# A change to a kernel

A Trainium2 kernel in Tile. Each change is traced through the code before it is run; then its result is given, and at the end why.

## The inputs

From the reference program:

~~~python
D_MODEL = 1024
BATCH = 1
SEQ = 2048
DEPTH = 2
DEC_BATCH = 8
DEC_SEQ = 4
PAST_LEN = 2048
PAGE_SIZE = 128
D_MIX = D_MODEL
HEAD_DIM = 64
ATT_WIDTH = D_MIX // 2
ATT_HEADS = ATT_WIDTH // HEAD_DIM
ATT_KV_HEADS = ATT_HEADS // 4
GROUP = ATT_HEADS // ATT_KV_HEADS
KV_WIDTH = ATT_KV_HEADS * HEAD_DIM
WINDOW = 128
ROPE_DIM = HEAD_DIM // 4
ROPE_THETA = 500000.0
DN_DK = 128
DN_DV = 128
DN_WIDTH = D_MIX - ATT_WIDTH
DN_HEADS = DN_WIDTH // DN_DV
DN_CONV_CH = DN_HEADS * (2 * DN_DK + DN_DV)
CONV_W = 4
CHUNK = 64
N_IN = 2 * ATT_WIDTH + 2 * KV_WIDTH + DN_CONV_CH + DN_WIDTH + 2 * DN_HEADS
EPS = 1e-6
kernel_name = 'hybrid_swa_sink_gated_delta_step'
F32 = jnp.float32
_drawn_inputs = setup_inputs
def setup_inputs(seed: int = 0) -> dict:
    key = jax.random.key(seed)
    ks = jax.random.split(key, 20)
    wb = min(WINDOW, PAST_LEN)
    nrm = jax.random.normal
    x_prompt = nrm(ks[0], (BATCH, SEQ, D_MODEL), F32)
    x_sample = nrm(ks[1], (DEC_BATCH, DEC_SEQ, D_MODEL), F32)
    cache_win_k = nrm(ks[2], (DEPTH, DEC_BATCH, wb, ATT_KV_HEADS, HEAD_DIM), F32)
    cache_win_v = nrm(ks[3], (DEPTH, DEC_BATCH, wb, ATT_KV_HEADS, HEAD_DIM), F32)
    state_conv = nrm(ks[4], (DEPTH, DEC_BATCH, CONV_W - 1, DN_CONV_CH), F32)
    state_delta = 0.1 * nrm(ks[5], (DEPTH, DEC_BATCH, DN_HEADS, DN_DK, DN_DV), F32)
    norm_g = 1.0 + 0.02 * nrm(ks[6], (DEPTH, D_MODEL), F32)
    w_in = nrm(ks[7], (DEPTH, D_MODEL, N_IN), F32) * (D_MODEL ** -0.5)
    q_norm_g = 1.0 + 0.02 * nrm(ks[8], (DEPTH, HEAD_DIM), F32)
    k_norm_g = 1.0 + 0.02 * nrm(ks[9], (DEPTH, HEAD_DIM), F32)
    sinks = 0.5 * nrm(ks[10], (DEPTH, ATT_HEADS), F32)
    conv_w = nrm(ks[11], (DEPTH, CONV_W, DN_CONV_CH), F32) * (CONV_W ** -0.5)
    a_log = jnp.log(jax.random.uniform(ks[12], (DEPTH, DN_HEADS), F32, 1.0, 16.0))
    dt = jnp.exp(jax.random.uniform(ks[13], (DEPTH, DN_HEADS), F32, math.log(1e-3), math.log(1e-1)))
    dt_bias = dt + jnp.log(-jnp.expm1(-dt))
    dn_norm_g = 1.0 + 0.02 * nrm(ks[14], (DEPTH, DN_DV), F32)
    w_out = nrm(ks[15], (DEPTH, D_MIX, D_MODEL), F32) * (D_MIX ** -0.5)
    return {'x_prompt': x_prompt, 'x_sample': x_sample, 'cache_win_k': cache_win_k,
            'cache_win_v': cache_win_v, 'state_conv': state_conv, 'state_delta': state_delta,
            'norm_g': norm_g, 'w_in': w_in, 'q_norm_g': q_norm_g, 'k_norm_g': k_norm_g,
            'sinks': sinks, 'conv_w': conv_w, 'a_log': a_log, 'dt_bias': dt_bias,
            'dn_norm_g': dn_norm_g, 'w_out': w_out}
def setup_inputs(seed=0):
    import zlib
    import numpy as np
    out = dict(_drawn_inputs(seed))
    spreads = {}
    factors = {'q_norm_g': 32.147, 'sinks': 200.0, 'dn_norm_g': 5.034}
    for name, (base, spread) in spreads.items():
        noise = np.random.default_rng([zlib.crc32(name.encode()), seed]).standard_normal(out[name].shape)
        drawn = base * np.exp(spread * noise) if base else spread * noise
        out[name] = __import__('jax').numpy.asarray(drawn.astype(out[name].dtype))
    for name, factor in factors.items():
        out[name] = (out[name] * factor).astype(out[name].dtype)
    return out
~~~

## The kernel

This version passes the check below. Parts that the changes do not touch are left out, as marked.

~~~python
from contextlib import ExitStack, nullcontext
from types import SimpleNamespace
import numpy as np
import concourse.bass as bass
import concourse.tile as tile
from concourse import mybir
from concourse._compat import with_exitstack
F32 = mybir.dt.float32
F32R = mybir.dt.float32r
BF16 = mybir.dt.bfloat16
I32 = mybir.dt.int32
AF = mybir.ActivationFunctionType
ALU = mybir.AluOpType
AX = mybir.AxisListType
P = 128
D = 1024
SEQ = 2048
DEPTH = 2
NB_S = 8
LS = 4
TS = NB_S * LS
PAST = 2048
HD = 64
WIN = 128
DC = 1536
EPS = 1e-6
T = 512
NG = SEQ // T
NT = T // P
W0C = 264
NEG = -1.0e30
LOG1P_C = [1.0 / (2 * n + 1) for n in range(8)]
BLOCKS = [(True, 0), (True, 1), (False, 0), (True, 2), (True, 3), (True, 4), (True, 5), (False, 1), (True, 6), (True, 7)]
Z_KQV = (W0C, W0C + 1024, W0C + 1536)
Z_AQ, Z_DG, Z_AG = W0C + 512, W0C + 2048, W0C + 2560
C_ID, C_U, C_SU, C_SL = 0, 128, 256, 384
C_END = 512
W = dict(k1=8, pre0=13, pre1=19, q0=18, q1=27, ir0=20, ir1=((32,) + (27,) * 3), iv0=(36, 31, 31, 31), iv1=(41, 36, 36, 36), att0=24, att1=47,
         qk0=29, qk1=35, sc0=(41,) * 4, sc1=52, sa0=-4, sa1=12, sp0=8, sp1=24, sh=(57, 66, 75, 84), shl=11, sx0=24, sx1=40, wla=4, wraw=3, xn0=2, xn1=8,
         md0=53, md1=55, ma0=45)
R3 = 3 * TS
S_COS, S_SIN, S_U, S_B, S_TRI, S_STR, S_BM = 0, 16, 32, 128, 224, 256, 288
S_END = 296
def _constants():
# ... lines 45 to 50 left out
    tri = np.where(i[:, None] <= i[None, :], 0.0, NEG)
    half = 8
    inv = np.power(np.float32(500000.0), -np.arange(half, dtype=np.float32) / np.float32(half)).astype(np.float32)
    def tables(pos):
        ang = pos.astype(np.float32)[:, None] * inv[None, :]
        co, si = np.cos(ang), np.sin(ang)
        return np.concatenate([co, co], 1), np.concatenate([-si, si], 1)
# ... lines 58 to 89 left out
def run(gen):
    while True:
        try:
            next(gen)
        except StopIteration as e:
            return e.value
class Tasks:
    def __init__(self):
        self.t = []
        self.at = 0
    def add(self, gen, n, s, e):
        self.t.append([gen, n, s, e, 0])
    def step(self):
        self.at += 1
        for x in self.t:
            gen, n, s, e, done = x
            if self.at > s:
                want = n if self.at >= e else n * (self.at - s) // (e - s)
                while x[4] < want:
                    next(gen, None)
                    x[4] += 1
                if self.at >= e:
                    for _ in gen:
                        pass
        self.t = [x for x in self.t if self.at < x[3]]
@with_exitstack
def hybrid_kernel(ctx, tc, a):
    nc = tc.nc
    V, A, G, PE = nc.vector, nc.scalar, nc.gpsimd, nc.tensor
    def pool(name, bufs=1, space=None):
        kw = {} if space is None else {"space": space}
        return ctx.enter_context(tc.tile_pool(name=name, bufs=bufs, **kw))
    cp = pool("cp")
    lp = pool("lp")
    tp_ = pool("tp")
    gp = pool("gp")
    wp = pool("wp")
    wk = pool("wk")
    f4p = pool("f4p")
    f2p = pool("f2p")
    sm = pool("sm", 2)
    dr = pool("dr", 1, bass.MemoryType.DRAM)
    ps_mm = pool("ps_mm", 4, bass.MemoryType.PSUM)
    ps_x = pool("ps_x", 4, bass.MemoryType.PSUM)
    def f4(shape, dt=F32, name="f4"):
        return f4p.tile(shape, dt, tag="f4", name=name, bufs=5)
    def f2(shape, dt=F32, name="f2"):
        return f2p.tile(shape, dt, tag="f2", name=name, bufs=9)
    def g8(shape, name):
        return gp.tile(shape, F32, tag="g8", name=name, bufs=3)
    def mmt(shape):
        return ps_mm.tile(shape, F32, tag="mm", name="mm")
    def xt_(shape):
        return ps_x.tile(shape, F32, tag="x", name="px")
    def smt(shape, nm, bufs=2):
        return sm.tile(shape, F32, tag=nm, name=nm, bufs=bufs)
    dma = nc.sync.dma_start
    cst = cp.tile([P, C_END], F32, name="cst")
    ident = cst[:, C_ID:C_ID + P]
    umat = cst[:, C_U:C_U + P]
    supper, slower = cst[:, C_SU:C_SU + P], cst[:, C_SL:C_SL + P]
    ones = cp.tile([P, P], F32, name="ones")
    identb = cp.tile([P, P], BF16, name="identb")
    tsb = cp.tile([P, P + 16], BF16, name="tsb")
    trib, selb = tsb[:, 0:P], tsb[:, P:]
    cs_s = cp.tile([R3, S_END], F32, name="cs_s")
    sel = cp.tile([P, 2, P], F32, name="sel")
    junk = cp.tile([P, P], BF16, name="junk")
    negc = cp.tile([P, 1], F32, name="negc")
    def rsqrt(out, x):
        n, m = x.shape
        t = sm.tile([P, 16], F32, tag="rs_t", name="rs_t", bufs=2)[:n, :m]
        V.tensor_scalar(t.bitcast(I32), x.bitcast(I32), 1, None, op0=ALU.logical_shift_right)
        V.tensor_scalar(out.bitcast(I32), t.bitcast(I32), -1, 0x5F3759DF, op0=ALU.mult, op1=ALU.add)
        for _ in range(3):
            V.scalar_tensor_tensor(t, out, -0.5, x, op0=ALU.mult, op1=ALU.mult)
            V.tensor_mul(t, t, out)
            V.scalar_tensor_tensor(out, t, 1.5, out, op0=ALU.add, op1=ALU.mult)
    def silu2(out, z, n, m):
        th = f2([P, m], name="th")
        A.activation(th[:n], z, AF.Tanh, scale=0.5)
        V.scalar_tensor_tensor(out, th[:n], 1.0, z, op0=ALU.add, op1=ALU.mult)
    kT = gp.tile([P, 4, (NT + 1) * P], F32R, tag="kT", name="kT", bufs=1)
    y1 = dr.tile([NG, 8, P, T], F32, name="y1")
    ys1 = dr.tile([TS, D], F32, name="ys1")
    def pieces_of(l):
        for k in range(8):
            yield a["w0"][l, :, k:k + 1, :]
        for feat, b in BLOCKS:
            if feat:
                for i in range(4):
                    yield a["wf"][l, b, :, 2 * i:2 * i + 2, :]
            else:
                for k in range(8):
                    yield a["wt"][l, b, :, k:k + 1, :]
        for b in range(2):
            for k in range(8):
                yield a["w_out"][l, b, :, k:k + 1, :]
    def pieces():
        for l in range(DEPTH):
            stash = []
            for gi in range(NG):
                for n, src in enumerate(pieces_of(l)):
                    if gi == 0:
                        kk, m = src.shape[1:]
                        stash.append(dr.tile([P, 2, kk, m], F32, name=f"hl{l}_{n}"))
                    yield src, stash[n], gi == 0
    wsrc = pieces()
    wready = []
    def fetch(first=False):
        while len(wready) < W["wla"]:
            src, half, split = next(wsrc, (None, None, None))
            if src is None:
                break
            kk, m = src.shape[1:]
            with nullcontext() if first else tc.high_priority():
                if split:
                    raw = wp.tile([P, kk, m], F32, tag="raw", name="raw", bufs=W["wraw"])
                    dma(raw, src)
                hl = wp.tile([P, 2, kk, m], F32R, tag="hl", name="hl", bufs=W["wla"] + 1)
                if split:
                    A.copy(hl[:, 0], raw)
                    G.tensor_sub(hl[:, 1], raw, hl[:, 0].bitcast(F32))
                else:
                    dma(hl.bitcast(F32), half)
            wready.append((hl[:, 0], hl[:, 1], (half, hl.bitcast(F32)) if split else None))
    def getw():
        fetch()
        w = wready.pop(0)
        if w[2]:
            dma(*w[2])
        return w
    PASSES = ((0, 0), (0, 1), (1, 0))
    tk = Tasks()
    def layer(l):
        L = SimpleNamespace(l=l)
        def lt(shape, nm, src=None):
            t = lp.tile(shape, F32, tag=nm, name=nm, bufs=1)
            if src is not None:
                dma(t, src)
            return t
        L.x_in, L.xs_in = (a["x_prompt"], a["x_sample"]) if l == 0 else (y1, ys1)
        L.y_out, L.ys_out = (y1, ys1) if l == 0 else (a["y_prompt"], a["y_sample"])
        L.g8 = smt([P, 8], "g8")
        dma(L.g8, a["norm_g"][l])
        yield L
        L.pb = lt([P, 144], "pb", a["pb"][l].partition_broadcast(P))
        L.pc = lt([P, 51], "pc", a["pc"][l])
        L.qkg = L.pb[:, 0:128].rearrange("p (a d) -> p a d", a=2)
        L.sinks, alog, L.dtb = L.pb[:, 128:136], L.pb[:, 136:140], L.pb[:, 140:144]
        L.convw = L.pc[:, 0:48].rearrange("p (a j) -> p a j", j=4)
        L.sink_s, dng, L.gqv = L.pc[:, 48:49], L.pc[:, 49:50], L.pc[:, 50:51]
        L.nsink = lt([P, 8], "nsink")
        V.tensor_scalar(L.nsink, L.sinks, -1.0, None, op0=ALU.mult)
        L.nsink_s = lt([P, 1], "nsink_s")
        V.tensor_scalar(L.nsink_s, L.sink_s, -1.0, None, op0=ALU.mult)
        L.ealog = lt([P, 4], "ealog")
        A.activation(L.ealog, alog, AF.Exp)
        L.dngh = lt([P, 1], "dngh")
        V.tensor_scalar(L.dngh, dng, 0.5, None, op0=ALU.mult)
        L.halo = lt([P, 12, 3], "halo")
        V.memset(L.halo, 0.0)
        L.S = gp.tile([P, 4, P], F32, tag="S", name="S", bufs=2)
        V.memset(L.S, 0.0)
        L.vt = None
        L.zs = dr.tile([TS, 3336], F32, name=f"zs{l}")
        L.xxs = dr.tile([NB_S, 7, DC], F32, name=f"xxs{l}")
        dma(L.xxs[:, 0:3, :], a["state_conv"][l])
        yield
    def x_norm(L, gi, out, first=False):
        xs = []
        for i in range(4):
            x = f4([P, 2, T], name="x")
            dma(x, L.x_in[gi, 2 * i:2 * i + 2].rearrange("k p t -> p k t"))
            xs += [x[:, 0], x[:, 1]]
        yield
        for k in range(8):
            sq = f2([P, T], name="xsq")
            A.activation(sq, xs[k], AF.Square)
            if k == 0:
                acc = sq
            else:
# ... lines 272 to 281 left out
        R = xt_([P, T])
        for tt in range(NT):
            PE.matmul(R[:, tt * P:(tt + 1) * P], rs[:, tt:tt + 1].to_broadcast([P, P]), ident, start=True, stop=True)
        if not first:
            pr, R = R, f2([P, T], name="R")
            A.copy(R, pr)
        out += [xs, R]
        yield
    def x_scale(L, kh, x, out):
        xT = tp_.tile([P, 2, 4, T], F32R, tag="T", name="xT", bufs=2)
        out.append(xT)
        xs, R = x
        for i in range(4):
            k = 4 * kh + i
            V.scalar_tensor_tensor(xs[k], xs[k], L.g8[:, k:k + 1], R, op0=ALU.mult, op1=ALU.mult)
            A.copy(xT[:, 0, i], xs[k])
            V.tensor_sub(xT[:, 1, i], xs[k], xT[:, 0, i].bitcast(F32))
            yield
    def sx_stage(L, out):
        xst = f4([TS, D], name="xst")
        dma(xst, L.xs_in)
        yield
        ss, rs = smt([TS, 1], "sxss"), smt([TS, 1], "sxrs")
        A.activation(f2([TS, D], BF16, name="xsq"), xst, AF.Square, accum_out=ss)
        V.tensor_scalar(ss, ss, 1.0 / D, EPS, op0=ALU.mult, op1=ALU.add)
        rsqrt(rs, ss)
        yield
        V.tensor_scalar(xst, xst, rs, None, op0=ALU.mult)
        yield
        sT = wk.tile([P, 8, 2, TS], F32R, tag="sT", name="sxT", bufs=1)
        pt = xt_([P, 8, TS])
        for k in range(8):
            PE.transpose(pt[:, k, :], xst[:, k * P:(k + 1) * P], ident[:TS, :TS])
        sx = f2([P, 8, TS], name="sx")
        V.tensor_mul(sx, pt, L.g8.unsqueeze(2).to_broadcast([P, 8, TS]))
        A.copy(sT[:, :, 0], sx)
        V.tensor_sub(sT[:, :, 1], sx, sT[:, :, 0].bitcast(F32))
        out.append(sT)
        yield
    def head_norm_rope(x, n, gain, cos, sin):
        _, aa, bb, _ = x.shape
        m = aa * bb
        xf = x.rearrange("p a b d -> p (a b) d")
# ... lines 325 to 331 left out
        V.tensor_mul(xf, xf, r[:n, :m].unsqueeze(2).to_broadcast([n, m, HD]))
        if gain is not None:
            V.tensor_mul(xf, xf, gain[:n].unsqueeze(1).to_broadcast([n, m, HD]))
        tt = f2([P, 2, 16, 16], name="rope")
# ... lines 336 to 366 left out
    def delta_out(po, rq, rq2, gate, on, n):
        m = po.shape[1]
        so = smt([P, 4], "so")[:n, :m]
        for h in range(m):
            A.activation(junk[:n], po[:n, h], AF.Square, accum_out=so[:, h:h + 1])
        V.tensor_mul(so, so, rq2)
        V.tensor_scalar(so, so, EPS, None, op0=ALU.add)
        ro = smt([P, 4], "ro")[:n, :m]
        rsqrt(ro, so)
        V.tensor_mul(ro, ro, rq)
        for h in range(m):
            V.scalar_tensor_tensor(on[:n, h], po[:n, h], ro[:, h:h + 1], gate[:n, h], op0=ALU.mult, op1=ALU.mult)
    def qscale(ss, n, m):
        rq = smt([P, 16], "rq")[:n, :m]
        rsqrt(rq, ss)
        V.tensor_scalar(rq, rq, P ** -0.5, None, op0=ALU.mult)
        rq2 = smt([P, 16], "rq2")[:n, :m]
        V.scalar_tensor_tensor(rq2, rq, 1.0 / P, rq, op0=ALU.mult, op1=ALU.mult)
        return rq, rq2
    def kscale(ss, b2, n, m):
        cc = smt([P, 16], "cc")[:n, :m]
        V.reciprocal(cc, ss)
        V.scalar_tensor_tensor(cc, cc, 0.5, b2, op0=ALU.mult, op1=ALU.mult)
        sqv = smt([P, 16], "sqv")[:n, :m]
        rsqrt(sqv, ss)
        V.scalar_tensor_tensor(sqv, sqv, 0.5, ss, op0=ALU.mult, op1=ALU.mult)
        return cc, sqv
    def block(X, n, kpp, feat, consume, sg=None, every=1):
# ... lines 395 to 398 left out
        for i in range(np_):
            w = getw()
            held.append((i, w))
            if feat or i > 1:
                todo = [(i, w, u) for u in range(na)]
            elif i == 0:
                todo = [(i, w, u) for u in range(na // 2)]
            else:
                todo = [(i, w, u) for u in range(na // 2)] + [x + (u,) for x in held for u in range(na // 2, na)]
            for j, ww_, u in todo:
                us = slice(u * P, (u + 1) * P)
                for kk in range(kpp):
                    k = kpp * j + kk
                    for q, (xh, wh) in enumerate(PASSES):
                        xx, ww = X(k)[:, xh], ww_[wh][:, kk]
                        lhs, rhs = (ww[:, us], xx) if feat else (xx[:, us], ww)
                        PE.matmul(pss[u], lhs, rhs, start=(k == 0 and q == 0), stop=(k == 7 and q == 2))
                if j == np_ - 1:
                    consume(u, pss[u])
            if sg is not None:
                sg.step(w)
            if i % every == every - 1:
                tk.step()
    class SampleProducts:
        def __init__(self, sT, blocks):
            self.gen = self.run(sT, blocks)
            next(self.gen)
        def step(self, piece):
            try:
                self.gen.send(piece)
            except StopIteration:
                pass
        def run(self, sT, blocks):
            w = yield
            for n, kpp, consume in blocks:
                pz = xt_([2 * TS, n])
                for i in range(8 // kpp):
                    for kk in range(kpp):
                        k = kpp * i + kk
                        if k:
                            PE.matmul(pz[0:TS], sT[:, k, 0], w[1][:, kk], start=False, stop=False)
                        PE.matmul(pz, sT[:, k].rearrange("p a b -> p (a b)"), w[0][:, kk], start=(k == 0), stop=(k == 7))
                        if not k:
                            PE.matmul(pz[0:TS], sT[:, k, 0], w[1][:, kk], start=False, stop=False)
                    if i == 8 // kpp - 1:
                        zt = f2([TS, n], name="zt")
                        A.copy(zt, pz[0:TS])
                        V.tensor_add(zt, zt, pz[TS:2 * TS])
                        consume(zt)
                    w = yield
    def sample_projections(L, sT):
        zcol = [0]
        def zstore(zt):
            n = zt.shape[1]
            dma(L.zs[:, zcol[0]:zcol[0] + n], zt)
            zcol[0] += n
        return SampleProducts(sT, [(W0C, 1, zstore)] + [(256, 2, zstore) if feat else (512, 1, zstore) for feat, _ in BLOCKS])
    def group(L, gi, xT, sg):
        l, halo, convw = L.l, L.halo, L.convw
        t0, at0 = gi * T, tk.at
        g = {}
        def add(gen, n, s, e):
            tk.add(gen, n, at0 + s, at0 + e)
        def proj(n, kpp, feat, consume, every=1):
            block(lambda k: xT[k // 4][:, :, k % 4], n, kpp, feat, consume, sg, every)
# ... lines 464 to 477 left out
        NC = NT * 4
        cosq, sinq = smt([P, NT, 16], "cosq", 1), smt([P, NT, 16], "sinq", 1)
        def gain(s, n):
            return L.qkg[:, 1, s:s + n].unsqueeze(1).to_broadcast([P, NT, n])
# ... lines 482 to 484 left out
        def kv_consume(tt, ps):
            A.copy(kall[:, tt], ps[:, 0:128])
            vt = wk.tile([P, P], F32, tag="vt", name="vt", bufs=5)
            V.tensor_copy(vt, ps[:, 128:256])
            V.tensor_copy(g["ba"][:, tt, :], ps[:, 256:264])
            vts.append(vt)
        def k_task():
            head_norm_rope(kall, P, L.qkg[:, 0], cos, sin)
# ... lines 493 to 507 left out
        def gate_task():
# ... lines 509 to 517 left out
            G3 = g["G3"] = sm.tile([P, P], BF16, tag="G3", name="G3", bufs=2)
# ... lines 519 to 528 left out
            GG = smt([P, 2, NC], "GG")
# ... lines 530 to 542 left out
        def q_task(qhs):
# ... lines 544 to 547 left out
            for tt in range(NT):
                q = gp.tile([P, 4, 2, P], F32R, tag="q", name="q", bufs=5)
# ... lines 550 to 553 left out
                for kv in range(2):
                    r, o = (slice(HD * s, HD * s + HD) for s in (kv, 1 - kv))
                    A.copy(q[r, :, kv], pt[r])
                    V.tensor_sub(q[o, :, kv], pt[r], q[r, :, kv].bitcast(F32))
                g["q"].append(q)
                yield
        def att_task():
            g["m0"] = []
            up = supper.bitcast(I32).unsqueeze(1).to_broadcast([P, 2, P])
            def scores(tt, jp, Pt):
                head = gi == 0 and tt == 0
                c0 = P if head else 0
                sps = [xt_([P, 2, 2 * P]) for _ in range(2)]
# ... lines 567 to 572 left out
                for kv in range(2):
                    s = Pt[:, kv, 2 * jp:2 * jp + 2]
                    A.copy(s, sps[kv][:, :, P:])
                    V.copy_predicated(s, up, negc.unsqueeze(1).to_broadcast([P, 2, P]) if head else sps[kv][:, :, 0:P])
            def softmax(Pt):
# ... lines 578 to 598 left out
            def turn(tt, Pt, kv, PT):
                pt = xt_([P, 4, P])
                for j in range(4):
                    PE.transpose(pt[:, j, :], Pt[:, kv, j], ident)
                for kb in range(1 if gi == 0 and tt == 0 else 0, 2):
                    ptt = PT[kv, kb] = f2([P, 4, P], name="PT")
                    V.tensor_mul(ptt, pt, (umat if kb else slower).unsqueeze(1).to_broadcast([P, 4, P]))
            def values(tt, PT):
                head = gi == 0 and tt == 0
                po = xt_([P, T])
                for kb in range(1 if head else 0, 2):
                    for kv in range(2):
                        PE.matmul(po[kv * HD:kv * HD + HD, :], vts[tt + kb][:, kv * HD:kv * HD + HD],
                                  PT[kv, kb].rearrange("p a b -> p (a b)"), start=(kb == 0 or head), stop=(kb == 1))
                if tt % 2 == 0:
                    g["m0"].append(gp.tile([P, 2, 4, P], F32, tag="q", name="m0", bufs=5))
                A.copy(g["m0"][tt // 2][:, tt % 2], po.rearrange("p (a b) -> p a b", a=4))
            last = None
            for tt in range(NT + 1):
                if tt < NT:
                    Pt = f4([P, 2, 4, P], name="Pt")
                    scores(tt, 0, Pt)
                    yield
                if last is not None:
                    turn(tt - 1, last, 0, PT)
                    yield
                if tt < NT:
                    scores(tt, 1, Pt)
                    softmax(Pt)
                    yield
                if last is not None:
                    turn(tt - 1, last, 1, PT)
                    yield
                    values(tt - 1, PT)
                    yield
                last, PT = Pt, {}
        KQ = gp.tile([P, 4, 2, T], F32, tag="KQ", name="KQ", bufs=1)
        def conv_tile(ft, ps, dest):
            A.activation(dest, ps, AF.Copy, scale=convw[:, ft, 3:4])
            for d in range(1, 4):
                w = convw[:, ft, 3 - d:4 - d]
                V.scalar_tensor_tensor(dest[:, d:], ps[:, 0:T - d], w, dest[:, d:], op0=ALU.mult, op1=ALU.add)
            V.tensor_copy(halo[:, ft, :], ps[:, T - 3:T])
            if gi > 0:
                V.tensor_add(dest[:, 0:3], dest[:, 0:3], hc[:, ft])
            silu2(dest, dest, P, T)
        def pre_task():
            ssk = smt([P, NC], "ssk")
            cc = g["cc"] = smt([P, NC], "cck")
            ck = smt([P, NC], "ck")
            Kd = g["Kd"] = g8([P, NT, 4, P], "Kd")
            AK = g["AK"] = gp.tile([P, NC, 2, P], F32, tag="AK", name="AK", bufs=1)
            ad = g["ad"] = dr.tile([NC, 4, 32, 32], F32, tag="ad", name="ad", bufs=2)
            for c in range(NT):
                cs = slice(c * P, (c + 1) * P)
                c4 = slice(4 * c, 4 * c + 4)
                pk = xt_([P, 4, P])
                for h in range(4):
                    PE.transpose(pk[:, h], KQ[:, h, 0, cs], ident)
                for h in range(4):
                    A.activation(junk, pk[:, h], AF.Square, accum_out=ssk[:, 4 * c + h:4 * c + h + 1])
                V.tensor_scalar(ssk[:, c4], ssk[:, c4], 4 * EPS, None, op0=ALU.add)
                V.reciprocal(cc[:, c4], ssk[:, c4])
                V.scalar_tensor_tensor(cc[:, c4], cc[:, c4], 0.5, g["b2"][:, c4], op0=ALU.mult, op1=ALU.mult)
                V.tensor_mul(ck[:, c4], cc[:, c4], g["ekd"][:, c4])
                V.tensor_mul(Kd[:, c], pk, ck[:, c4].unsqueeze(2).to_broadcast([P, 4, P]))
                pgr = xt_([P, 4, P])
                for h in range(4):
                    PE.matmul(pgr[:, h], selb[:, 4 * c + h:4 * c + h + 1].to_broadcast([P, P]), g["G3"], start=(h == 0),
                              stop=False, skip_group_check=True)
                    PE.matmul(pgr[:, h], identb, trib, start=False, stop=(h == 3), skip_group_check=True)
                for h in range(4):
                    ch = 4 * c + h
                    A.activation(AK[:, ch, 1], pgr[:, h], AF.Exp, bias=g["nG"][:, ch:ch + 1])
                yield
                pa = xt_([P, 4, P])
                for h in range(4):
                    PE.matmul(pa[:, h], KQ[:, h, 0, cs], KQ[:, h, 0, cs], start=True, stop=True)
                for h in range(4):
                    ch = 4 * c + h
                    V.scalar_tensor_tensor(AK[:, ch, 0], pa[:, h], cc[:, ch:ch + 1], AK[:, ch, 1], op0=ALU.mult,
                                           op1=ALU.mult)
                for bq in range(4):
                    b = slice(32 * bq, 32 * bq + 32)
                    dma(ad[4 * c:4 * c + 4, bq].rearrange("h j i -> j h i"), AK[b, 4 * c:4 * c + 4, 0, b])
                yield
            sqv = g["sqv"] = smt([P, NC], "sqvk")
            rsqrt(sqv, ssk)
            V.scalar_tensor_tensor(sqv, sqv, 0.5, ssk, op0=ALU.mult, op1=ALU.mult)
        nblk = NC * 4
        def inv_rows():
            ad = g["ad"]
            if gi > 0:
                At = [wp.tile([P, 16, 32], F32, tag="raw", name="At", bufs=W["wraw"]) for _ in range(2)]
            else:
                At = f4([P, 32, 32], name="At")
                At = [At[:, 0:16], At[:, 16:32]]
            Xh = f2([P, 32, 16], name="Xh")
            V.memset(Xh, 0.0)
            for hf in range(2):
                r = slice(nblk * hf, nblk * hf + nblk)
                for i in range(2):
                    dma(At[i][r], ad.rearrange("a b j i -> (a b) j i")[:, 16 * i:16 * i + 16])
                V.memset(Xh[r].rearrange("p a b -> p (a b)")[:, 16 * hf:512:33], 1.0)
            yield
            for j in range(31):
                n, m = 31 - j, j // 2 + 1
                pr = f2([P, n, m], name="pr")
                G.tensor_mul(pr, At[j // 16][:, j % 16, j + 1:].unsqueeze(2).to_broadcast([P, n, m]),
                             Xh[:, j, 0:m].unsqueeze(1).to_broadcast([P, n, m]))
                G.tensor_sub(Xh[:, j + 1:, 0:m], Xh[:, j + 1:, 0:m], pr)
                yield
            X = g["X"] = f4([nblk, 32, 32], name="X")
            for hf in range(2):
                G.tensor_copy(X[:, :, hf:32:2], Xh[nblk * hf:nblk * hf + nblk])
            yield
        def inv_task():
            AK, X = g["AK"], g["X"]
            xd = dr.tile([NC, 4, 32, 32], F32, tag="xd", name="xd", bufs=2)
            dma(xd.rearrange("a b i j -> (a b) i j"), X)
            Xd = f2([P, NC, 32], name="Xd")
            dma(Xd, xd.rearrange("a b i j -> (b i) a j"))
            Xc = f4([64, NC, 64], name="Xc")
            dma(Xc[0:32, :, 0:32], xd[:, 0].rearrange("a i j -> i a j"))
            dma(Xc[32:64, :, 32:64], xd[:, 1].rearrange("a i j -> i a j"))
            V.memset(Xc[0:32, :, 32:64], 0.0)
            yield
            for bq in range(4):
                b = slice(32 * bq, 32 * bq + 32)
                V.transpose(AK[b, :, 0, b], Xd[b])
            p1 = xt_([P, NC, 32])
            for ch in range(NC):
                for p in range(2):
                    r0, r1 = 64 * p, 64 * p + 32
                    PE.matmul(p1[r1:r1 + 32, ch], AK[r0:r0 + 32, ch, 0, r1:r1 + 32], Xd[r0:r0 + 32, ch], start=True,
                              stop=True, tile_position=(r0, r1))
            T1 = f2([P, NC, 32], name="T1")
            A.copy(T1[32:64], p1[32:64])
            V.tensor_copy(T1[96:128], p1[96:128])
            yield
            p2 = xt_([P, NC, 32])
            for ch in range(NC):
                for p in range(2):
                    r0, r1 = 64 * p, 64 * p + 32
                    y22 = AK[r1:r1 + 32, ch, 0, r1:r1 + 32]
                    PE.matmul(p2[r0:r0 + 32, ch], T1[r1:r1 + 32, ch], y22, start=True, stop=True, tile_position=(r1, r0))
                    if p == 0:
                        PE.matmul(p2[r1:r1 + 32, ch], y22, T1[r1:r1 + 32, ch], start=True, stop=True,
                                  tile_position=(r1, r1))
            for p in range(2):
                r0, r1 = 64 * p, 64 * p + 32
                V.tensor_scalar(AK[r0:r0 + 32, :, 0, r1:r1 + 32], p2[r0:r0 + 32], -1.0, None, op0=ALU.mult)
            A.mul(Xc[32:64, :, 0:32], p2[32:64], -1.0)
            yield
            T2 = f4([P, NC, 64], name="T2")
            def first(p3, ch, i):
                PE.matmul(p3[64:128, i], AK[0:64, ch, 0, 64:128], Xc[:, ch], start=True, stop=True, tile_position=(0, 64))
            def second(p4, ch, i):
                PE.matmul(p4[0:64, i], T2[64:128, ch], AK[64:128, ch, 0, 64:128], start=True, stop=True,
                          tile_position=(64, 0))
            nh = NC // 8
            for hf in range(nh + 1):
                p3 = xt_([P, 8, 64]) if hf < nh else None
                p4 = xt_([P, 8, 64]) if hf else None
                for i in range(8):
                    if hf:
                        second(p4, 8 * hf - 8 + i, i)
                    if hf < nh:
                        first(p3, 8 * hf + i, i)
                if hf < nh:
                    A.copy(T2[64:128, 8 * hf:8 * hf + 8], p3[64:128])
                if hf:
                    V.tensor_scalar(AK[0:64, 8 * hf - 8:8 * hf, 0, 64:128], p4[0:64], -1.0, None, op0=ALU.mult)
                yield
        def qk_task():
            AK = g["AK"]
# ... lines 775 to 792 left out
        def v_consume(h, ps):
            vT = f2([P, T], name="vT")
            conv_tile(8 + h, ps, vT)
            pv = xt_([P, NT, P])
            for c in range(NT):
                PE.transpose(pv[:, c], vT[:, c * P:(c + 1) * P], ident)
            V.tensor_mul(g["vp"][:, :, h, :], pv,
                         g["sqv"].rearrange("p (c h) -> p c h", h=4)[:, :, h].unsqueeze(2).to_broadcast([P, NT, P]))
        def scan_task():
            AK, Kd, vp = g["AK"], g["Kd"], g["vp"]
            g["on"] = []
            for c in range(NT):
                S = L.S
# ... lines 806 to 824 left out
                w = f2([P, 4, P], name="w")
                A.copy(w, pw)
                yield
                psu = xt_([P, 4, P])
                for h in range(4):
                    PE.matmul(psu[:, h], Kd[:, c, h], w[:, h], start=True, stop=True)
                S2 = L.S = gp.tile([P, 4, P], F32, tag="S", name="S", bufs=2)
# ... lines 832 to 839 left out
                delta_out(oq, g["rq"][:, c4], g["rq2"][:, c4], g["dgate"][:, c].rearrange("p (h d) -> p h d", h=4), oq, P)
                g["on"].append(oq)
                yield
            if gi == NG - 1:
                dma(a["p_delta"][l, 0].rearrange("h k v -> k h v"), L.S)
        def mixd_task():
            mixD = g["mixD"] = tp_.tile([P, 2, 4, T], F32R, tag="T", name="mixD", bufs=2)
            for c in range(NT):
                pt = xt_([P, 4, P])
                for h in range(4):
                    PE.transpose(pt[:, h], g["on"][c][:, h], ident)
                dst = mixD[:, :, :, c * P:(c + 1) * P]
                A.activation(dst[:, 0], pt, AF.Copy, scale=L.dngh)
                V.scalar_tensor_tensor(dst[:, 1], pt, L.dngh, dst[:, 0].bitcast(F32), op0=ALU.mult, op1=ALU.subtract)
                yield
        def conv_state():
            ph = xt_([36, P])
            PE.transpose(ph, halo.rearrange("p a b -> p (a b)"), ident)
            hs = f2([36, P], name="hs")
            V.tensor_copy(hs, ph)
            for kind, off in ((0, 512), (1, 0), (2, 1024)):
                for h in range(4):
                    dma(a["p_conv"][l, 0][:, off + h * P:off + (h + 1) * P], hs[12 * kind + 3 * h:12 * kind + 3 * h + 3, :])
            yield
# ... lines 864 to 870 left out
        def q_consume(u, ps):
            for hb in range(2):
                A.copy(qhs[hb][:, u], ps[:, 256 * hb:256 * hb + 256].rearrange("p (a d) -> p a d", d=HD))
        proj(512, 1, False, q_consume)
        add(q_task(qhs), 6, W["q0"], W["q1"])
# ... lines 876 to 891 left out
        def ag_consume(j, ps):
            gt = gts[j] = f2([P, T], name="gt")
            silu2(gt, ps, P, T)
        def mixa_task():
            mixA = g["mixA"] = tp_.tile([P, 2, 4, T], F32R, tag="T", name="mixA", bufs=2)
            for j in range(4):
                for hf in range(2):
                    cs = slice(hf * T // 2, (hf + 1) * T // 2)
                    m, gt = g["m0"][hf][:, :, j], gts[j][:, cs].rearrange("p (a b) -> p a b", a=2)
                    hi, lo = (mixA[:, s, j, cs].rearrange("p (a b) -> p a b", a=2) for s in range(2))
                    V.tensor_mul(m, m, gt)
                    A.copy(hi, m)
                    G.tensor_sub(lo, m, hi.bitcast(F32))
                if j == 1:
                    yield
# ... lines 907 to 912 left out
    def out_proj(L, gi, g, smT):
        sg = None
        if smT is not None:
            yts = [f2([TS, T], name="yt") for _ in range(2)]
            for cb in range(2):
                dma(yts[cb], L.xs_in[:, cb * T:(cb + 1) * T])
            def sconsume(cb):
                def f(zt):
                    V.tensor_add(yts[cb], yts[cb], zt)
                    dma(L.ys_out[:, cb * T:(cb + 1) * T], yts[cb])
                return f
# ... lines 924 to 928 left out
            def consume(u, ps):
                V.tensor_add(xr[u], ps, xr[u])
                dma(L.y_out[gi, 4 * cb + u], xr[u])
            block(lambda k: g["mixD" if k > 3 else "mixA"][:, :, k % 4], T, 1, True, consume, sg)
    us, bs = cs_s[:TS, S_U:S_U + R3], cs_s[:TS, S_B:S_B + R3]
    BM = cs_s[:, S_BM:S_BM + NB_S]
    def s1(shape, nm):
        return smt(shape, nm, 1)
    def sample_att(L):
        l, zs, n = L.l, L.zs, TS
        smT = L.smT = wk.tile([P, 8, 2, TS], F32R, tag="sT", name="smT", bufs=1)
# ... lines 940 to 947 left out
        for i, part in ((0, qk[:, 0:2]), (1, qk[:, 2:10])):
            head_norm_rope(part.unsqueeze(1), n, L.qkg[:, i], cs_s[:n, S_COS:S_COS + 16].unsqueeze(1),
                           cs_s[:n, S_SIN:S_SIN + 16].unsqueeze(1))
            yield
        for src, dst, new in ((a["cache_win_k"], a["s_win_k"], qk[:n, 0:2, :]),
                              (a["cache_win_v"], a["s_win_v"], vn.rearrange("t (a d) -> t a d", d=HD))):
            dma(dst[l, :, 0:WIN - LS], src[l, :, LS:WIN])
            for b in range(NB_S):
                dma(dst[l, b, WIN - LS:WIN], new[b * LS:(b + 1) * LS])
# ... lines 957 to 973 left out
        for hb in range(2):
            pt = xt_([P, 4, P])
            for b in range(4):
                PE.transpose(pt[:, b], kc[:, 4 * hb + b], ident)
            A.copy(kcT[:, 4 * hb:4 * hb + 4], pt)
        yield
        pS = xt_([P, 2, 256])
# ... lines 981 to 1007 left out
        PsT = f2([P, 2, P], name="PsT")
        A.copy(PsT, pt)
        PnT = f2([n, 2, P], name="PnT")
        V.tensor_copy(PnT, pt2)
# ... lines 1012 to 1038 left out
        V.tensor_mul(att, att, gt)
        A.copy(smT[:, 0:4, 0], att)
        V.tensor_sub(smT[:, 0:4, 1], att, smT[:, 0:4, 0].bitcast(F32))
        yield
    def sample_pre(L):
# ... lines 1044 to 1051 left out
        for kind, off in kinds:
# ... lines 1053 to 1066 left out
            ys = wk.tile([P, 4, n], F32, tag="skqv", name="skqv", bufs=3)
            silu2(ys.rearrange("p a b -> p (a b)"), y.rearrange("p a b -> p (a b)"), P, 4 * n)
            L.kqv.append(ys)
            yield
        ba = s1([P, 1, 8], "bas")
# ... lines 1072 to 1079 left out
        GG = s1([R3, 2, 4], "sGG")
# ... lines 1081 to 1123 left out
    def sample_head(L, h):
# ... lines 1125 to 1147 left out
        G.memset(kq, 0.0)
        for i, y in enumerate((kT, qT)):
            V.tensor_copy(kq[:, :, LS * i:LS * i + LS], y.rearrange("p (b l) -> p b l", l=LS))
        A.copy(kv3[:, 0], kT.unsqueeze(1).to_broadcast([P, 3, n]))
        A.copy(kv3[:, 1], vT.unsqueeze(1).to_broadcast([P, 3, n]))
        yield
        pkq = xt_([P, 2, P])
        for b in range(NB_S):
            r0 = 32 * (b % 4)
            PE.matmul(pkq[r0:r0 + 32, b // 4], kq[:, b], S0[:, b], start=True, stop=True, tile_position=(0, r0))
        A.copy(kqs, pkq)
        yield
        pt = xt_([P, 3, P])
# ... lines 1161 to 1164 left out
        V.tensor_scalar(r, pt[:R3, 2], L.ssqv[:, hs], None, op0=ALU.mult)
        V.scalar_tensor_tensor(r, pt[:R3, 0], L.neG[:, hs], r, op0=ALU.mult, op1=ALU.add)
        V.tensor_copy(o[:, 0], pt[R3:, 0])
        V.tensor_scalar(o[:, 0], o[:, 0], L.eG[:n, hs], None, op0=ALU.mult)
        V.tensor_scalar(kd, pt[:R3, 1], L.sck[:, hs], None, op0=ALU.mult)
        kd3 = wk.tile([R3, P], F32R, tag="kd3", name="kd3", bufs=1)
        V.tensor_copy(kd3, kd)
        V.tensor_sub(kd3[n:2 * n], kd[n:2 * n], kd3[n:2 * n].bitcast(F32))
        yield
        w = r
        for i in range(LS - 1):
            pm = xt_([R3, P])
            PE.matmul(pm, AKs[:, 0].rearrange("p a b -> p (a b)"), w[:n], start=True, stop=True)
            w2 = hw[:, 1 + i % 2]
            V.tensor_sub(w2, r, pm)
            w = w2
            yield
        pm = xt_([n, P])
        PE.matmul(pm, AKs[:, 1, 0], w[:n], start=True, stop=True)
        V.tensor_add(o[:, 0], o[:, 0], pm)
        w3 = wk.tile([R3, P], F32R, tag="w3", name="w3", bufs=1)
        V.tensor_copy(w3, w)
        V.tensor_sub(w3[2 * n:3 * n], w[2 * n:3 * n], w3[2 * n:3 * n].bitcast(F32))
        wbd = f4([R3, NB_S, P], F32R, name="wbd")
        V.tensor_mul(wbd, w3.bitcast(F32).unsqueeze(1).to_broadcast([R3, NB_S, P]),
                     BM.unsqueeze(2).to_broadcast([R3, NB_S, P]))
        yield
        for hb in range(2):
            pu = xt_([P, 4, P])
            PE.matmul(pu, kd3, wbd[:, 4 * hb:4 * hb + 4], start=True, stop=True)
            for b in range(4):
                bb = 4 * hb + b
                V.scalar_tensor_tensor(S0[:, bb], S0[:, bb], L.glb[:, h, bb:bb + 1], pu[:, b], op0=ALU.mult, op1=ALU.add)
        dma(a["s_delta"][l, :, h].rearrange("b k v -> k b v"), S0)
        gate = f2([n, 1, P], name="sgate")
        silu2(gate[:, 0], dg, n, P)
        delta_out(o, L.srq[:n, hs], L.srq2[:n, hs], gate, o, n)
        yield
        pt = xt_([P, n])
        PE.transpose(pt, o[:, 0], ident[:n, :n])
        hi, lo = L.smT[:, 4 + h, 0], L.smT[:, 4 + h, 1]
        A.activation(hi, pt, AF.Copy, scale=L.dngh)
        V.scalar_tensor_tensor(lo, pt, L.dngh, hi.bitcast(F32), op0=ALU.mult, op1=ALU.subtract)
        yield
    xT, x = [], []
    lgen = layer(0)
    L = next(lgen)
    dma(cst[:, 0:P], a["const"][:, 0:P])
    xg = x_norm(L, 0, x, True)
    next(xg)
    fetch(True)
    V.memset(ones, 1.0)
    V.memset(negc, NEG)
    for kv in range(2):
        V.memset(kT[HD * (1 - kv):HD * (2 - kv), 2 + kv].bitcast(F32), 0.0)
    run(xg)
    for kh in range(2):
        run(x_scale(L, kh, x, xT))
    dma(cst[:, P:], a["const"][:, P:])
    dma(cs_s, a["const_s"])
    dma(sel, a["const_k"])
    V.tensor_copy(identb, ident)
    tsf = f2([P, P + 16], name="tsf")
    dma(tsf, a["const_t"])
    V.tensor_copy(tsb, tsf)
    run(lgen)
    for l in range(DEPTH):
        for gi in range(NG):
            at = tk.at
            if gi == 2:
                tk.add(sample_att(L), 10, at + W["sa0"], at + W["sa1"])
                tk.add(sample_pre(L), 11, at + W["sp0"], at + W["sp1"])
                for h in range(4):
                    s = at + W["sh"][h]
                    tk.add(sample_head(L, h), 10, s, s + W["shl"])
            if gi == 0:
                sx = []
                tk.add(sx_stage(L, sx), 4, at + W["sx0"], at + W["sx1"])
            sg = sample_projections(L, sx[0]) if gi == 1 else None
            g = group(L, gi, xT, sg)
            at, xT, x, Ln, gn = tk.at, [], [], L, gi + 1
            if gi == NG - 1 and l < DEPTH - 1:
                lgen = layer(l + 1)
                Ln, gn = next(lgen), 0
                tk.add(lgen, 1, at + 4, at + 8)
            if gn < NG:
                tk.add(x_norm(Ln, gn, x), 7, at + W["xn0"], at + W["xn1"])
                for kh in range(2):
                    tk.add(x_scale(Ln, kh, x, xT), 4, at + 11 + 4 * kh, at + 15 + 2 * kh)
            out_proj(L, gi, g, L.smT if gi == NG - 1 else None)
            L = Ln
_OUTS = [
    ("y_prompt", (NG, 8, P, T)), ("y_sample", (NB_S, LS, D)),
    ("p_win_k", (DEPTH, 1, WIN, 2, HD)), ("p_win_v", (DEPTH, 1, WIN, 2, HD)),
    ("p_conv", (DEPTH, 1, 3, DC)), ("p_delta", (DEPTH, 1, 4, P, P)),
    ("s_win_k", (DEPTH, NB_S, WIN, 2, HD)), ("s_win_v", (DEPTH, NB_S, WIN, 2, HD)),
    ("s_conv", (DEPTH, NB_S, 3, DC)), ("s_delta", (DEPTH, NB_S, 4, P, P)),
]
def _layout(inputs):
    x = {k: np.asarray(v) for k, v in inputs.items()}
    heads = [kv * 4 + j for j in range(4) for kv in range(2)]
    perm = np.concatenate([np.arange(h * HD, (h + 1) * HD) for h in heads])
    r = np.arange
    first = np.concatenate([r(512, 640), r(640, 768), r(3328, 3336)])
    feat = np.concatenate([r(1792, 2304), r(1280, 1792), r(2304, 2816), 768 + perm])
    tok = np.concatenate([perm, r(2816, 3328)])
    rows = lambda v: v.reshape(DEPTH, P, -1)
    gqv = np.concatenate([np.ones((DEPTH, 16), np.float32), x["q_norm_g"][:, 16:]] * 2, 1)
    convw = x["conv_w"].reshape(DEPTH, 4, 3, 4, P)[:, :, [1, 0, 2]].transpose(0, 4, 2, 3, 1)
    sinks = np.stack([np.repeat(x["sinks"], LS, axis=1)] * 4, 1)
    w = x["w_in"]
    out = {
        "x_prompt": x["x_prompt"].reshape(NG, T, 8, P).transpose(0, 2, 3, 1),
        "x_sample": x["x_sample"].reshape(TS, D),
        "w0": w[:, :, first].reshape(DEPTH, 8, P, W0C).transpose(0, 2, 1, 3),
        "wf": w[:, :, feat].reshape(DEPTH, 8, P, 8, 256).transpose(0, 3, 2, 1, 4),
        "wt": w[:, :, tok].reshape(DEPTH, 8, P, 2, 512).transpose(0, 3, 2, 1, 4),
        "w_out": x["w_out"][:, np.concatenate([perm, r(512, 1024)]), :].reshape(DEPTH, 8, P, 2, 512).transpose(0, 3, 2, 1, 4),
        "norm_g": x["norm_g"].reshape(DEPTH, 8, P).transpose(0, 2, 1),
        "pb": np.concatenate([x["k_norm_g"], x["q_norm_g"], x["sinks"], x["a_log"], x["dt_bias"]], 1),
        "pc": np.concatenate([rows(convw), rows(sinks), rows(x["dn_norm_g"]), rows(gqv)], 2),
        "cache_win_k": x["cache_win_k"], "cache_win_v": x["cache_win_v"],
        "state_conv": x["state_conv"], "state_delta": x["state_delta"],
    }
    out["const"], out["const_s"], out["const_m"], out["const_t"], out["const_r"], out["const_k"] = _constants()
    return {k: np.ascontiguousarray(v) for k, v in out.items()}
def kernel(**inputs):
    import concourse.bacc as _bacc
    from concourse.bass_utils import run_bass_kernel_spmd as _run
    nc = _bacc.Bacc("TRN2", target_bir_lowering=False, num_devices=1)
    arrays, aps = {}, {}
    for name, v in _layout(inputs).items():
        arrays[f"in_{name}_dram"] = v
        aps[name] = nc.dram_tensor(f"in_{name}_dram", v.shape, mybir.dt.from_np(v.dtype), kind="ExternalInput").ap()
    for i, (name, shape) in enumerate(_OUTS):
        ap = nc.dram_tensor(f"out_{i}_dram", shape, F32, kind="ExternalOutput").ap()
        if name == "y_sample":
            ap = ap.rearrange("b t d -> (b t) d")
        aps[name] = ap
    with tile.TileContext(nc) as tc:
        hybrid_kernel(tc, aps)
    r = _run(nc, [arrays], core_ids=[0])
    out = [np.asarray(r.results[0][f"out_{i}_dram"]) for i in range(len(_OUTS))]
    out[0] = np.ascontiguousarray(out[0].reshape(NG, D, T).transpose(0, 2, 1)).reshape(1, SEQ, D)
    return tuple(out)
~~~

## The check

Each version is built for the chip and then run in the instruction-level simulator with its race detector on. The run must end, and the outputs must be finite and agree with the reference within bounds. A version can fail by a data race, a semaphore race, a deadlock, NaN or inf, wrong values, a read of memory that it has not written, or a refusal by the build. The simulator fills memory that was never written with NaN and refuses most reads of bytes that still belong to an earlier tile. Tile gives a tile its slot at its first write; tiles of one tag take their slots in the order in which the code first writes them, while other ready work may be reordered; a deadlock over slots is found when the kernel is built.

## Change 1, to the kernel above

~~~diff
--- before.py
+++ after.py
@@ -187,13 +187,26 @@
                 yield a["w_out"][l, b, :, k:k + 1, :]
     def pieces():
         for l in range(DEPTH):
-            stash = []
             for gi in range(NG):
-                for n, src in enumerate(pieces_of(l)):
-                    if gi == 0:
-                        kk, m = src.shape[1:]
-                        stash.append(dr.tile([P, 2, kk, m], F32, name=f"hl{l}_{n}"))
-                    yield src, stash[n], gi == 0
+                for src, half in zip(pieces_of(l), halves[l]):
+                    yield src, half, gi == 0 and l == 0
+    halves = [[dr.tile([P, 2, *src.shape[1:]], F32, name=f"hl{l}_{n}") for n, src in enumerate(pieces_of(l))]
+              for l in range(DEPTH)]
+    def presplit(l, n0, n1):
+        raw, todo = None, list(zip(pieces_of(l), halves[l]))[n0:n1] + [(None, None)]
+        for src, half in todo:
+            if raw is not None:
+                halve(raw, to)
+            if src is not None:
+                raw, to = wp.tile([P, *src.shape[1:]], F32R, tag="raw", name="raw", bufs=W["wraw"]), half
+                dma(raw.bitcast(F32), src)
+            yield
+    def halve(raw, to):
+        hi = wp.tile(list(raw.shape), F32R, tag="raw", name="hi", bufs=W["wraw"])
+        A.copy(hi, raw.bitcast(F32))
+        G.tensor_sub(raw, raw.bitcast(F32), hi.bitcast(F32))
+        dma(to[:, 0], hi.bitcast(F32))
+        dma(to[:, 1], raw.bitcast(F32))
     wsrc = pieces()
     wready = []
     def fetch(first=False):
@@ -688,7 +701,7 @@
         nblk = NC * 4
         def inv_rows():
             ad = g["ad"]
-            if gi > 0:
+            if gi > 0 or l > 0:
                 At = [wp.tile([P, 16, 32], F32, tag="raw", name="At", bufs=W["wraw"]) for _ in range(2)]
             else:
                 At = f4([P, 32, 32], name="At")
@@ -1237,6 +1250,10 @@
                 for h in range(4):
                     s = at + W["sh"][h]
                     tk.add(sample_head(L, h), 10, s, s + W["shl"])
+            if gi > 0 and l < DEPTH - 1:
+                n = 24 * (gi - 1)
+                tk.add(presplit(l + 1, n, n + 8), 9, at + 1, at + 17)
+                tk.add(presplit(l + 1, n + 8, n + 24), 17, at + 33, at + 67)
             if gi == 0:
                 sx = []
                 tk.add(sx_stage(L, sx), 4, at + W["sx0"], at + W["sx1"])
~~~

### Trace

1. Hunks in order.
 - `pieces()`: the per-layer `stash` goes; the DRAM tiles now come from `halves[l]`, and the split flag becomes `gi == 0 and l == 0`.
 - `halves`: all `hl{l}_{n}` tiles of both layers, in pool `dr`, are named up front.
 - `presplit`/`halve`: new users of tag `raw` in `wp` (3 slots), one ScalarE copy, one GpSimd subtract and three DMAs per piece.
 - `inv_rows`: layer 1, group 0 takes `At` from tag `raw` rather than `f4`.
 - main loop: two presplit tasks for each of gi = 1, 2, 3 of layer 0, and a new local `n`.

2. Are all layer 1 pieces covered? `pieces_of` yields 8 for w0. BLOCKS has 8 feature blocks of 4 (32) and 2 token blocks of 8 (16), and w_out gives 16, so the total is 72. The tasks take n = 0, 24, 48, with slices [n, n+8) and [n+8, n+24): 0..8, 8..24, 24..32, 32..48, 48..56, 56..72. Every piece appears once. The old split path for l = 1 is gone, so each half must come from these tasks, and it does.

3. Does each generator do its last piece? `todo` has 8 real entries plus `(None, None)`. Trip 0: `raw is None`, so only raw0 is loaded. Trip 1: `halve(raw, to)` uses raw0 and half0, then loads raw1. Trip 8: raw7 is halved with half7, and `src is None` loads nothing. That makes 9 yields, matching the count 9; 16 pieces give 17. `to` is bound together with `raw`, so it is never read unbound and never one piece off. In addition, `Tasks.step` drains the generator at `self.at >= e`.

4. Are layer 1 halves written in code before they are read? Steps per group: the products consume 56 pieces outside w_out, and out_proj consumes 16. The `every` arguments and the block calls are partly left out, but the constants `md1=55` and the x_scale windows inside the out_proj phase fit at most 56 + 16 = 72 steps. The last presplit of gi = 3 ends at `at + 67`. The first layer 1 read is the fetch ahead: `len(wready) < W["wla"]` with wla = 4 takes layer 1's piece 0 about four pieces before the end of gi = 3. Pieces 0..3 were handled in gi = 1 anyway. Pieces 56..71 are written by step 67 of gi = 3 and read well into layer 1. Even if some calls stepped less often, the late pieces are consumed more than 50 pieces into layer 1.

5. Can the high-priority read `dma(hl.bitcast(F32), half)` overtake the two writes `dma(to[:, 0], ...)` and `dma(to[:, 1], ...)`? The Trainium skill says that DMAs on one queue are not ordered and that a dependent one must wait for the earlier completion semaphore. `half` and `to` are the same `dr` tile object, so the read is traced against both writes and the waits are generated. Priority cannot remove a traced dependency. This is the same kind of DRAM round trip as getw's `dma(*w[2])`, where the tile object is likewise the link.

6. Shapes and contents. `to` is [P, 2, kk, m]; `to[:, 0]` is [P, kk, m], equal to hi and raw, with kk*m = 264, 512 or 512. `hi` is the F32R rounding of raw by `A.copy(hi, raw.bitcast(F32))`; low is `raw - hi`, written as F32R. The old path made the same two values in `hl[:, 0]` and `hl[:, 1]` on the same engines. So the DRAM bytes equal those layer 1 groups 1..3 used before, and group 0 reads the same ones back.

7. Is the in-place `G.tensor_sub(raw, raw.bitcast(F32), hi.bitcast(F32))` safe? Output and first input have identical addresses and steps, all 4-byte elements in SBUF, and each core stays on its own 16 partitions. The ScalarE copy reads raw before this write, which is a write-after-read across engines on one tile, traced; the subtract also needs hi from that copy. The store of hi and the store of raw follow their writers by traced dependencies. No PSUM operand reaches GpSimd.

8. Slots of tag `raw`, 3 in all. First writes run raw0, hi0, raw1, hi1, raw2. raw0 takes slot 0, hi0 slot 1, raw1 slot 2. hi1 needs raw0 or hi0 free; their last readers are the subtract and the two stores, all earlier in code and not dependent on hi1. A middle trip: raw2 waits for another of these stores. Nothing waits on a later writer.

9. Can `At` interleave with them? `At` needs two slots for 31 rows. The adding line for inv_rows is left out; the constants give ir0 = 20, ir1 = 27 for gi > 0, and presplit runs at 1..17 and 33..67, on either side. Suppose they did meet: with At0, At1 and raw_i holding the slots, the copy into hi_i would wait for At0, whose readers are G multiplies that need only `Xh` and `pr`, not hi_i; other ready work may go ahead of the blocked copy. That closes without relying on the unseen line.

10. Layer 1, group 0 with `At` in `raw`. [P, 16, 32] is 2 KiB per partition, the size of a 512-wide raw. No fetch in layer 1 allocates raw, since split is false, and no presplit runs there (`l < DEPTH - 1`). The last presplit tiles precede it and release on their stores. `At[i][r]` and `At[j // 16][:, j % 16, j + 1:]` index separate tiles as for gi > 0; the two halves hf fill partitions 0..63 and 64..127, so all 128 are written. `f4` loses one user, which only relaxes it.

11. Layer 0, group 0 still uses raw for splitting and f4 for `At`, since `gi > 0 or l > 0` is false. The fetch of gi = 1 pieces at its end loads halves without raw, so the raw users before gi = 1 are all finished by their copy and subtract.

12. Names. `halves` is bound before `wsrc = pieces()` is first advanced. `l` in inv_rows comes from `l, halo, convw = L.l, ...`. The new outer `n` might shadow something: printed helpers bind their own n, and a nested function whose binding is unseen could not have found an outer `n` before this change, so it has one locally. DRAM names stay unique, and bufs = 1 in `dr` makes no tile wait for another. SBUF size is unchanged: raw keeps 3 slots of the same maximum.

13. Weighing: piece coverage, values, slots and order all close. The riskiest new access is the layer 1 fetch of `half`, now written by two separate stores rather than one; it is closed by both stores targeting the very tile yielded by `zip(pieces_of(l), halves[l])`, all coming earlier in code. What remains is the omitted task-adding and step-count lines. The forecast is a pass.

Verdict before the run: it passes the check (chance of passing: 90 in 100).

### Result

The version passed the check. It also gave the right result on a Trainium2 chip.

## Why change 1 passed

A near version produced NaN or inf:

~~~text
NonfiniteError: hl1_69_242 has 131072 nan elements, 100%
~~~

From that version to this one:

~~~diff
--- before.py
+++ after.py
@@ -1252,7 +1252,7 @@
                     tk.add(sample_head(L, h), 10, s, s + W["shl"])
             if gi > 0 and l < DEPTH - 1:
-                n = 23 * (gi - 1)
-                tk.add(presplit(l + 1, n, n + 7), 8, at + 1, at + 17)
-                tk.add(presplit(l + 1, n + 7, n + 23), 17, at + 33, at + 67)
+                n = 24 * (gi - 1)
+                tk.add(presplit(l + 1, n, n + 8), 9, at + 1, at + 17)
+                tk.add(presplit(l + 1, n + 8, n + 24), 17, at + 33, at + 67)
             if gi == 0:
                 sx = []
~~~

The easiest place to break is coverage. Layer 1 no longer splits its own weights: `yield src, half, gi == 0 and l == 0` makes every layer 1 fetch run `dma(hl.bitcast(F32), half)`. Each of the 72 tiles in `halves[1]` must therefore be stored by `presplit` during layer 0.

`n = 24 * (gi - 1)` gives 0, 24 and 48 for gi = 1, 2, 3. The slices `n, n + 8` and `n + 8, n + 24` then cover 0..71 with no gap. The counts 9 and 17 are one more than 8 and 16, because the last trip of `presplit` only halves the piece loaded before it.

The near version used 23, with slices of 7 and 16. Its last slice is 53..69 exclusive, so pieces 69, 70 and 71 are never stored. The message names `hl1_69_242`, the first of them. Its 131072 elements are 128 * 2 * 1 * 512, one `w_out` piece, and 100% are NaN because no store touched the tile.

The deciding rule, that memory never written holds NaN, comes from the check's description. The coverage count comes from the code. The near version on a chip: not run.

Order holds too. Both stores in `halve` and the later fetch use the same `dr` tile, so Tile traces the dependency. That supplies the completion wait which the Trainium skill's DMA page requires of a DMA that reads what another wrote.

The trace in hindsight. The forecast was right. Step 2 decided it, listing the six slices up to 72, and step 3 showed that the last piece of each slice is halved. The near run confirms that this count is what matters.

One support in step 4 is false: "the x_scale windows inside the out_proj phase". For kh = 1 the window ends at `at + 15 + 2 * kh`, which is at + 17, while `w_out` has 16 pieces, so it closes one step into the next group. The conclusion does not need it.

Step 4's total of steps, step 9's window for `inv_rows` and step 12's remark on shadowed names rested on left-out lines or a guess. The pass settles that the halves are stored in time, that the shared `raw` slots do not deadlock, and that the new `n` does no harm.

To carry over. When work that each consumer did for itself moves into slices scheduled earlier, add up the slices against the full number of pieces. Also check that a generator which finishes each piece one trip late gets its extra trip.
